# A change to a kernel

A Trainium2 kernel in Tile. Each change is traced through the code before it is run; then its result is given, and at the end why.

## The inputs

From the reference program:

~~~python
D_MODEL = 1024
BATCH = 1
SEQ = 512
DEPTH = 2
N_A = DEPTH // 2
N_B = DEPTH - N_A
MEM_LEN = 256
MEM_HEADS = 4
MEM_HEAD_DIM = D_MODEL // 8
MEM_WIDTH = MEM_HEADS * MEM_HEAD_DIM
CONV_DIM = D_MODEL
CONV_WIDTH = 3
FOX_HEADS = 8
FOX_HEAD_DIM = D_MODEL // FOX_HEADS
FOX_WIDTH = FOX_HEADS * FOX_HEAD_DIM
D_FF = ((8 * D_MODEL // 3 + 255) // 256) * 256
Q_BLOCK = 128
RMS_EPS = 1e-6
NEG_INF = float(np.finfo(np.float32).min)
kernel_name = 'yoco_shortconv_fox_macaron_memory'
_drawn_inputs = setup_inputs
def setup_inputs(seed: int = 0) -> dict:
    key = jax.random.key(seed)
    ks = jax.random.split(key, 20)
    f32 = jnp.float32
    def w(k, shape, fan_in):
        return jax.random.normal(k, shape, f32) * (fan_in ** -0.5)
    def gain(k, shape):
        return 1.0 + 0.02 * jax.random.normal(k, shape, f32)
    a_in_cols = 3 * CONV_DIM + MEM_WIDTH
    b_in_cols = FOX_WIDTH + MEM_WIDTH
    return {
        'x': jax.random.normal(ks[0], (BATCH, SEQ, D_MODEL), f32),
        'mem': jax.random.normal(ks[1], (BATCH, MEM_LEN, D_MODEL), f32),
        'ffn_norm': gain(ks[2], (DEPTH, 2, D_MODEL)),
        'ffn_w_gate_up': w(ks[3], (DEPTH, 2, D_MODEL, 2 * D_FF), D_MODEL),
        'ffn_w_down': w(ks[4], (DEPTH, 2, D_FF, D_MODEL), D_FF),
        'mix_norm': gain(ks[5], (DEPTH, D_MODEL)),
        'mem_norm': gain(ks[6], (D_MODEL,)),
        'mem_w_kv': w(ks[7], (DEPTH, D_MODEL, 2 * MEM_WIDTH), D_MODEL),
        'a_w_in': w(ks[8], (N_A, D_MODEL, a_in_cols), D_MODEL),
        'a_conv_w': w(ks[9], (N_A, CONV_WIDTH, CONV_DIM), CONV_WIDTH),
        'a_w_out': w(ks[10], (N_A, CONV_DIM + MEM_WIDTH, D_MODEL), CONV_DIM + MEM_WIDTH),
        'kv_norm': gain(ks[11], (D_MODEL,)),
        'w_kvf': w(ks[12], (D_MODEL, 2 * FOX_WIDTH + FOX_HEADS), D_MODEL),
        'b_f': jax.random.uniform(ks[13], (FOX_HEADS,), f32, minval=1.0, maxval=6.0),
        'b_w_q': w(ks[14], (N_B, D_MODEL, b_in_cols), D_MODEL),
        'b_w_out': w(ks[15], (N_B, FOX_WIDTH + MEM_WIDTH, D_MODEL), FOX_WIDTH + MEM_WIDTH),
        'final_norm': gain(ks[16], (D_MODEL,)),
    }
def setup_inputs(seed=0):
    import zlib
    import numpy as np
    out = dict(_drawn_inputs(seed))
    spreads = {}
    factors = {'ffn_norm': 3.481, 'mem_norm': 8.0, 'kv_norm': 8.0, 'final_norm': 2.856}
    for name, (base, spread) in spreads.items():
        noise = np.random.default_rng([zlib.crc32(name.encode()), seed]).standard_normal(out[name].shape)
        drawn = base * np.exp(spread * noise) if base else spread * noise
        out[name] = __import__('jax').numpy.asarray(drawn.astype(out[name].dtype))
    for name, factor in factors.items():
        out[name] = (out[name] * factor).astype(out[name].dtype)
    return out
~~~

## The kernel

This version passes the check below. Parts that the changes do not touch are left out, as marked.

~~~python
from contextlib import ExitStack
import numpy as np
import concourse.bass as bass
import concourse.tile as tile
from concourse import mybir
from concourse._compat import with_exitstack
F32 = mybir.dt.float32
F32R = mybir.dt.float32r
AF = mybir.ActivationFunctionType
ALU = mybir.AluOpType
AX = mybir.AxisListType
PSUM = bass.MemoryType.PSUM
P = 128
T = 512
D = 1024
# ... lines 16 to 22 stand in the diff
TB = T // P
EPS = 1e-6
SCALE = P**-0.5
NEG = -(2.0**126)
# ... lines 27 to 63 stand in the diff
            yield (
                self.nc.scalar.activation(hi[:, c], raw[:, c], AF.Copy),
                self.nc.vector.tensor_tensor(
                    out=lo[:, c], in0=raw[:, c], in1=hi[:, c].bitcast(F32), op=ALU.subtract
                ),
            )
# ... lines 70 to 78 stand in the diff
    nc = tc.nc
    cpool = ctx.enter_context(tc.tile_pool(name="cpool", bufs=1))
    wpool = ctx.enter_context(tc.tile_pool(name="wpool", bufs=2))
    spool = ctx.enter_context(tc.tile_pool(name="spool", bufs=1))
    small = ctx.enter_context(tc.tile_pool(name="small", bufs=4))
    ppool = ctx.enter_context(tc.tile_pool(name="ppool", bufs=1, space=PSUM))
    W = Weights(nc, wpool)
    count = [0]
# ... lines 87 to 97 stand in the diff
    cst = cpool.tile([P, NCONST], F32, name="cst")
    vec = cpool.tile([P, NVEC], F32, name="vec")
    epst = cpool.tile([P, 1], F32, name="epst")
    onesr, idr, maskr = (cpool.tile([P, P], F32R, name=s) for s in ("onesr", "idr", "maskr"))
# ... lines 102 to 111 stand in the diff
    def split_scaled(src, g, hi, lo):
        return nc.scalar.activation(hi, src, AF.Copy, scale=g), nc.vector.scalar_tensor_tensor(
            out=lo, in0=src, scalar=g, in1=hi.bitcast(F32), op0=ALU.mult, op1=ALU.subtract
        )
    class Stats:
        def __init__(self, n=T):
            self.n, self.ss, self.row, self.col = n, None, None, None
        def add(self, x, engine=nc.vector):
            sq = slot("t")
            i = nc.scalar.activation(sq, x, AF.Square)
            if self.ss is None:
                self.ss = sq
            else:
                engine.tensor_tensor(out=self.ss, in0=self.ss, in1=sq, op=ALU.add)
            return i
        def step1(self, c=None):
            c = c or slice(0, self.n)
            n = c.stop - c.start
            hi, lo = slot("t", F32R), slot("t", F32R)
            split(self.ss[:, c], hi[:, :n], lo[:, :n])
            tot = bank("aux")
            nc.tensor.matmul(tot[:, :n], onesr, hi[:, :n], start=True, stop=False)
            nc.tensor.matmul(tot[:, :n], onesr, lo[:, :n], start=False, stop=True)
            self.root = slot("t")
            nc.scalar.activation(self.root[:, :n], tot[:, :n], AF.Sqrt, bias=epst, scale=1.0 / D)
            self.row = small.tile([P, T], F32, tag="r", name=name("r"), bufs=2)
            for at in range(0, n, P):
                o = slice(at, at + P)
                nc.vector.reciprocal(self.row[:, o], self.root[:, o])
        def columns(self):
            nb = self.n // P
            ps = bank("aux")
            for b in range(nb):
                c = slice(b * P, (b + 1) * P)
                nc.tensor.transpose(ps[:, c], self.row[:, c], ident)
            self.col = small.tile([P, TB], F32, tag="rc", name=name("rc"))
            nc.scalar.activation(
                self.col[:, :nb], ps[:, : nb * P].rearrange("p (b c) -> p b c", c=P)[:, :, 0], AF.Copy
            )
    class Normed:
        def __init__(self, col):
            self.col, self.hi, self.lo = col, [None] * KD, [None] * KD
        def add(self, k, x):
# ... lines 155 to 168 stand in the diff
    plan_ffn(0)
    chunks(A["ain"])
    chunks(A["wout"][0])
    plan_ffn(1)
    plan_ffn(2)
    chunks(A["wqm"])
    chunks(A["wq"][:2])
    chunks(A["wout"][1, :2])
    chunks(A["wq"][2:])
    W.add(A["wf"], (KD * NH,))
# ... lines 179 to 185 stand in the diff
    nc.sync.dma_start(out=vec, in_=A["vec"])
    for i, t in enumerate(M):
        if i % 2 == 0:
            next(first)
        k = slice(2 * i, 2 * i + 2)
        nc.sync.dma_start(out=t.rearrange("p (a m) -> p a m", m=ML), in_=A["memT"][:, k, :])
    nc.vector.memset(epst, EPS)
    zero = slot(dt=F32R)
    nc.vector.memset(zero.bitcast(F32), 0.0)
    warm = bank()
    for _ in range(10):
        nc.tensor.matmul(warm, zero[:, :P], zero, start=True, stop=True)
    def block(w, i):
        return w[0][:, i * P : (i + 1) * P], w[1][:, i * P : (i + 1) * P]
    def project(nd, n=T, mid=None):
        w = W.next()
        ps = bank()
        for k in range(KD):
            if mid and k == 2:
                mid()
            mm3(ps[:, :n], *block(w, k), nd.hi[k], nd.lo[k], k == 0, k == KD - 1)
        return ps
    def project_tokens(nd, nb, mid={}):
        ps = [bank() for _ in range(nb)]
        for half in range(4):
            if half in mid:
                mid[half]()
            wh, wl = W.next()
            for b in range(nb):
                c = slice(b * P, (b + 1) * P)
                for i in range(2):
# ... lines 217 to 273 stand in the diff
            if d // per not in self.w:
                self.w[d // per] = W.next(ahead)
            if d not in self.ps:
                self.ps[d] = bank()
            for k in range(self.done[d], upto):
                wh, wl = block(self.w[d // per], d % per * self.nk + k)
                mm3(self.ps[d], wh, wl, *self.y[k], k == 0, k == self.nk - 1)
            self.done[d] = upto
# ... lines 282 to 292 stand in the diff
        t = slot("t")
        nc.vector.scalar_tensor_tensor(
            out=t, in0=ps, scalar=scalar, in1=r, op0=ALU.mult, op1=ALU.mult
        )
        q = parts()
        split(t, *q)
# ... lines 299 to 301 left out
    def pipeline(n, lead, project_, scores, turn, values, fill):
        fill = list(fill)
        def ahead(i):
            if i < n:
                project_(i)
            elif fill:
                fill.pop(0)()
        for i in range(lead):
            ahead(i)
        scores(0)
        for i in range(n):
            ahead(i + lead)
            if i:
                values(i - 1)
            turn(i)
            if i + 1 < n:
                scores(i + 1)
        while fill:
            fill.pop(0)()
        values(n - 1)
# ... lines 322 to 326 left out
    def mem_heads(q, mk, mv, y):
        es, pts = {}, {}
        def scores(h):
            nm, sums, e, pair = col4("nm"), col4("su"), [], None
            for b in range(TB):
# ... lines 332 to 337 left out
                if b % 2:
                    nc.vector.tensor_reduce(
                        out=nm[:, b - 1 : b + 1], in_=ps.rearrange("p (a m) -> p a m", m=ML),
                        axis=AX.X, op=ALU.max, negate=True,
# ... lines 342 to 365 left out
    mst, mn = Stats(ML), Normed(V_MEM)
# ... lines 367 to 370 left out
    for k in range(KD):
        if k % 4 == 0:
            in_order(next(w0))
        if k % 2 == 0:
            both = parts()
        c = slice(k % 2 * ML, (k % 2 + 1) * ML)
        mn.hi[k], mn.lo[k] = both[0][:, c], both[1][:, c]
        g = vec[:, V_MEM + k : V_MEM + k + 1]
        in_order(split_scaled(M[k // 2][:, c], g, mn.hi[k], mn.lo[k]))
    for i in w0:
        pass
    for _ in range(W.SPLIT):
        for pair in W.begin():
# ... lines 384 to 398 stand in the diff
        wait = []
        for h in range(MH):
            if l == 0 and h == 2:
                mem_stats()
            wait.append((h, project(mn, ML)))
# ... lines 404 to 410 stand in the diff
                vs = project_tokens(mn, 2, {1: mst.step1})
                mst.columns()
# ... lines 413 to 429 stand in the diff
            wait.append((h, project(nd, mid=st.step1 if h == 1 else None)))
            if h:
                for i, ps in wait:
                    q[i] = scaled(ps, SCALE, st.row)
                wait.clear()
        return project_
    def conv_channels(ch, pc, pu, pb):
        gc, v, acc = slot("t"), slot("t"), slot("t")
# ... lines 438 to 442 left out
        nc.scalar.activation(acc, v, AF.Copy, scale=w[2])
        for back, wi in ((1, w[1]), (2, w[0])):
# ... lines 445 to 448 left out
        nc.vector.tensor_tensor(out=gc, in0=pb, in1=rb, op=ALU.mult)
        nc.vector.tensor_tensor(out=gc, in0=gc, in1=acc, op=ALU.mult)
        yt.append(parts())
        split(gc, *yt[-1])
    q, ym, yt, early = {}, {}, [], []
    def conv_early():
        early.append(project(nd))
# ... lines 456 to 477 stand in the diff
    st2.columns()
    rkv, rkvc = st2.row, st2.col
    wf = W.next()
    psf = bank("aux")
    for k in range(KD):
        m = slice(k * NH, (k + 1) * NH)
        mm3(psf[:NH, :], wf[0][:, m], wf[1][:, m], kvn.hi[k], kvn.lo[k], k == 0, k == KD - 1)
    z, e, w1, lw, dw, rw = (slot("t")[:NH, :] for _ in range(6))
# ... lines 486 to 496 left out
    cT, cp = slot("t"), slot(dt=F32R)
    nc.vector.memset(cT[:32, :], 0.0)
    nc.vector.memset(e, 1.0)
    nc.vector.tensor_tensor_scan(out=cT[:NH, :], data0=e, data1=z, initial=0.0, op0=ALU.mult, op1=ALU.add)
    nc.scalar.activation(cp[:32, :], cT[:32, :], AF.Copy)
    nc.vector.tensor_tensor(
        out=cp[32:64, :], in0=cT[:32, :], in1=cp[:32, :].bitcast(F32), op=ALU.subtract
    )
# ... lines 505 to 511 stand in the diff
    for b in range(TB):
        nc.tensor.transpose(
            pq[:, b * NH : (b + 1) * NH], cT[:NH, b * P : (b + 1) * P], ident[:NH, :NH]
        )
    cq = small.tile([P, TB, NH], F32, tag="cq", name="cq", bufs=1)
    nc.scalar.activation(cq.rearrange("p b h -> p (b h)"), pq[:, : TB * NH], AF.Copy)
    nc.scalar.activation(idr, ident, AF.Copy)
    nc.scalar.activation(maskr, cst[:, C_MASK : C_MASK + P], AF.Copy)
    nc.scalar.activation(selr, cst[:64, C_SEL:], AF.Copy)
    project_values(1)
    yt, kk, vv, es, pts = {}, {}, {}, {}, {}
    S_AT = [(1, 0), (2, 0), (1, P), (0, 0)]
    P_AT = [(0, 0), (1, 0), (2, 0), (1, 3 * P)]
# ... lines 525 to 527 left out
    def scores(h):
# ... lines 529 to 534 left out
        mx, nm, sums = col4("mx"), col4("nm"), col4("su")
        ps, t = [bank() for _ in range(3)], [slot("t") for _ in range(3)]
        es[h] = [None] * TB
        for blocks in ((3,), (0, 2), (1,)):
            at = []
# ... lines 540 to 556 left out
    def turn(h):
# ... lines 558 to 565 left out
        for i in range(3):
            for b in range(TB):
                if P_AT[b][0] == i:
                    for q in range(b, TB):
                        at = P_AT[b][1] + (q - b) * P
# ... lines 571 to 573 left out
            c = slice(0, WIDTH[i])
            split(pt[i][:, c], pts[h][i][0][:, c], pts[h][i][1][:, c])
    def values(h):
        ps = bank()
        for b in range(TB):
            i, at = P_AT[b]
            c = slice(at, at + T - b * P)
# ... lines 581 to 587 stand in the diff
            lambda: (op.run(0, 5), op.run(1, 5, 1)),
            lambda: (op.run(0, 6), op.run(2, 6, 0)),
# ... lines 590 to 596 stand in the diff
            self.st = st
            self.xg = [[slot() for _ in range(KD // 2)] for _ in range(2)]
            tc.keep_in_program_order(nc.scalar.activation(self.small("warm")[:, :1], epst, AF.Sqrt))
        def small(self, s):
            return small.tile([P, 2], F32, tag=s, name=name(s), bufs=2)
        def gain(self, d, y, h):
            n = self.N
            nc.scalar.activation(
                self.xg[h][d // 2][:, d % 2 * n : (d % 2 + 1) * n], y[:, h * n : (h + 1) * n], AF.Copy,
                scale=vec[:, V_FIN + d : V_FIN + d + 1],
            )
# ... lines 608 to 632 stand in the diff
                diag[h] = slot("t")
                nc.vector.tensor_tensor(
                    out=diag[h][:, :n].rearrange("p (b c) -> p b c", c=P),
                    in0=ident.unsqueeze(1).to_broadcast([P, 2, P]),
# ... lines 637 to 643 stand in the diff
                row[h] = slot("t")
                nc.scalar.activation(row[h][:, :n], rb[:, :n], AF.Copy)
            def results(h, engines):
                for i, engine in enumerate(engines):
                    o = slot("t").rearrange("p (a t) -> p a t", t=n)
                    engine.tensor_tensor(
                        out=o, in0=self.xg[h][i].rearrange("p (a t) -> p a t", t=n),
                        in1=row[h][:, :n].unsqueeze(1).to_broadcast([P, 2, n]), op=ALU.mult,
# ... lines 652 to 666 stand in the diff
        k, n = w.shape[-2] // P, w.shape[-1] // P
        v = w.reshape(*w.shape[:-2], k, P, n, P)
        return np.moveaxis(v, (-2, -3), (-4, -3))
    def pairs(t, per):
        n = t.shape[0]
        v = t.reshape(n // per, per, *t.shape[1:])
        return np.ascontiguousarray(np.moveaxis(v, 1, 2)).reshape(n // per, P, -1)
    def moving(w):
        n = w.shape[1] // T
        v = w.reshape(2, 4, P, n, T).transpose(3, 0, 2, 1, 4)
        return np.ascontiguousarray(v).reshape(2 * n, P, 4 * T)
    def cols(v):
        return np.asarray(v).reshape(-1, P).T
    g = {}
# ... lines 681 to 689 stand in the diff
    )
    t = tiles(a["a_w_in"][0])
    order = [24, 25, 26, 27] + [i for c in range(KD) for i in (8 + c, 16 + c, c)]
# ... lines 693 to 699 stand in the diff
    g["wf"] = np.ascontiguousarray(kvf[:, 2 * D :].reshape(KD, P, NH).transpose(1, 0, 2)).reshape(P, -1)
    tk, tq = tiles(kvf[:, :D]), tiles(a["b_w_q"][0])
    g["wqm"] = pairs(tq[NH:], 2)
    g["wk"], g["wq"] = pairs(tk, 2), pairs(tq[:NH], 2)
    vec = np.zeros((P, NVEC), f)
    vec[:, V_FFN : V_FFN + 32] = cols(a["ffn_norm"])
    vec[:, V_MIX : V_MIX + 16] = cols(a["mix_norm"])
    vec[:, V_MEM : V_MEM + 8] = cols(a["mem_norm"])
# ... lines 708 to 713 left out
    cst[:, C_ID : C_ID + P] = np.eye(P)
    cst[:, C_ONE : C_ONE + P] = 1.0
    cst[:, C_MASK : C_MASK + P] = np.where(np.triu(np.ones((P, P)), 1) > 0, NEG, 0.0)
    cst[np.arange(NH), C_SEL + np.arange(NH)] = 1.0
    cst[32 + np.arange(NH), C_SEL + np.arange(NH)] = 1.0
    g["cst"] = cst
    return g
def kernel(**inputs):
# ... lines 722 to 728 stand in the diff
        arrays[f"in_{k}"] = v
        aps[k] = nc.dram_tensor(
            f"in_{k}", v.shape, mybir.dt.from_np(v.dtype), kind="ExternalInput"
        ).ap()
    out = nc.dram_tensor("out_0", (P, KD, T), F32, kind="ExternalOutput").ap()
# ... lines 734 to 738 left out
~~~

## The check

Each version is built for the chip and then run in the instruction-level simulator with its race detector on. The run must end, and the outputs must be finite and agree with the reference within bounds. A version can fail by a data race, a semaphore race, a deadlock, NaN or inf, wrong values, a read of memory that it has not written, or a refusal by the build. The simulator fills memory that was never written with NaN and refuses most reads of bytes that still belong to an earlier tile. Tile gives a tile its slot at its first write; tiles of one tag take their slots in the order in which the code first writes them, while other ready work may be reordered; a deadlock over slots is found when the kernel is built. The race detector takes semaphore waits and drains, with what follows from them, as order. Queue order serves between TensorE's matmuls and transposes, except in the row-tile case below; on another engine it does not order a compute instruction's write after an earlier compute instruction's read, whatever the distance. It also counts as data races, when nothing orders them, two engines on one PSUM bank and 32-partition quadrant, reads included; two matmuls from different row tiles of one tiling mode into one bank and quadrant; and two Pool instructions in which different Q7 cores both read or both write the same 16 partitions, the cores being counted from each operand's start partition. A wait on an engine's compute instruction covers its earlier compute instructions. Most reads of SBUF or PSUM bytes last written under another tensor's name are refused, padding included.

## Change 1, to the kernel above

~~~diff
--- before.py
+++ after.py
@@ -16,7 +16,10 @@
 KD = D // P
 FF = 2816
 NF = FF // P
-HALVES = [(0, 11), (11, 22)]
+H = T // 2
+KP = KD // 2
+BY_PAIRS = [k for d in range(KP) for k in (d, d + KP)]
+GROUPS = [(0, 3), (3, 6), (6, 9), (9, 11)]
 ML = 256
 MH = 4
 NH = 8
@@ -27,37 +30,72 @@
 V_FFN, V_MIX, V_MEM, V_KV, V_FIN, V_CONV, V_BF, NVEC = 0, 32, 48, 56, 64, 72, 96, 97
 C_ID, C_ONE, C_MASK, C_SEL, NCONST = 0, 128, 256, 384, 392
 class Weights:
-    LOAD, SPLIT = 3, 2
+    LOAD, SUMS, SPLIT = 8, 5, 2
     def __init__(self, nc, pool):
         self.nc, self.pool = nc, pool
-        self.todo, self.raw, self.parts = [], {}, {}
-        self.loaded = self.split = self.used = 0
+        self.units, self.parts = [], {}
+        self.loaded = self.summed = self.split = self.used = 0
     def add(self, ap, widths=(1024, 1024), step=1024):
         at = 0
         for w in widths:
-            self.todo.append((ap[:, at : at + w], step))
+            self.units.append(({"ap": ap[:, at : at + w], "step": step}, None))
             at += w
         assert at == ap.shape[1]
+    def block(self, ap):
+        item = {"ap": ap, "w": ap.shape[1] // 4}
+        return [(item, q) for q in range(4)]
+    def tile(self, tag, dt=F32, bufs=4):
+        n = self.count = getattr(self, "count", 0) + 1
+        return self.pool.tile([P, 1024], dt, tag=tag, name=f"{tag}{n}", bufs=bufs)
     def load(self):
-        n = self.loaded
+        item, q = self.units[self.loaded]
         self.loaded += 1
-        ap, step = self.todo[n]
-        w = ap.shape[1]
-        self.raw[n] = self.pool.tile([P, 1024], F32, tag="wr", name=f"wr{n}", bufs=4)
-        for a in range(0, w, step):
-            c = slice(a, min(a + step, w))
-            self.nc.sync.dma_start(out=self.raw[n][:, c], in_=ap[:, c])
-            yield
+        if q is None:
+            ap, step = item["ap"], item["step"]
+            w = ap.shape[1]
+            item["raw"] = self.tile("wr")
+            for a in range(0, w, step):
+                c = slice(a, min(a + step, w))
+                self.nc.sync.dma_start(out=item["raw"][:, c], in_=ap[:, c])
+                yield
+        elif "r" not in item:
+            w = item["w"]
+            item["r"] = [self.tile("wr") for _ in range(2)]
+            for r, a in zip(item["r"], (0, 2 * w)):
+                self.nc.sync.dma_start(out=r[:, : 2 * w], in_=item["ap"][:, a : a + 2 * w])
+    def load_to(self, n):
+        while self.loaded < min(len(self.units), n):
+            for _ in self.load():
+                pass
+    def sums(self):
+        item, q = self.units[self.summed]
+        self.summed += 1
+        if q is None or "s" in item:
+            return
+        self.load_to(self.summed)
+        w, (r0, r1) = item["w"], item["r"]
+        a11, a12, a22, a21 = r0[:, :w], r0[:, w : 2 * w], r1[:, :w], r1[:, w : 2 * w]
+        item["s"] = sa, sb = [self.tile("ws") for _ in range(2)]
+        tt = self.nc.gpsimd.tensor_tensor
+        tt(out=sa[:, :w], in0=a21, in1=a22, op=ALU.add)
+        tt(out=sa[:, w : 2 * w], in0=sa[:, :w], in1=a11, op=ALU.subtract)
+        tt(out=sb[:, :w], in0=a12, in1=sa[:, w : 2 * w], op=ALU.subtract)
+        tt(out=sb[:, w : 2 * w], in0=a11, in1=a21, op=ALU.subtract)
+    def sums_to(self, n):
+        while self.summed < min(len(self.units), n):
+            self.sums()
     def begin(self):
         i = self.split
         self.split += 1
-        while self.loaded < min(len(self.todo), i + 1 + self.LOAD):
-            for _ in self.load():
-                pass
-        ap, step = self.todo[i]
-        w, raw = ap.shape[1], self.raw.pop(i)
-        hi = self.pool.tile([P, 1024], F32R, tag="wh", name=f"wh{i}", bufs=3)
-        lo = self.pool.tile([P, 1024], F32R, tag="wl", name=f"wl{i}", bufs=3)
+        item, q = self.units[i]
+        self.load_to(i + 1)
+        if q is None:
+            step, raw, w = item["step"], item["raw"], item["ap"].shape[1]
+        else:
+            self.sums_to(i + 1)
+            w = item["w"] * (1 if q == 3 else 2)
+            step, raw = w, (item["r"][0], *item["s"], item["r"][1])[q]
+        hi, lo = self.tile("wh", F32R, 4), self.tile("wl", F32R, 4)
         self.parts[i] = (hi, lo)
         for a in range(0, w, step):
             c = slice(a, min(a + step, w))
@@ -70,9 +108,11 @@
     def next(self, ahead=SPLIT):
         i = self.used
         self.used += 1
-        while self.split < min(len(self.todo), i + 1 + ahead):
+        while self.split < min(len(self.units), i + 1 + ahead):
             for _ in self.begin():
                 pass
+        self.load_to(i + 1 + self.LOAD)
+        self.sums_to(i + 1 + self.SUMS)
         return self.parts.pop(i)
 @with_exitstack
 def model(ctx: ExitStack, tc: tile.TileContext, A, out):
@@ -87,11 +127,20 @@
     def name(s):
         count[0] += 1
         return f"{s}_{count[0]}"
-    SLOTS = {"s": 66, "t": 12}
+    SLOTS = {"s": 58, "t": 16}
     def slot(tag="s", dt=F32):
         return spool.tile([P, T], dt, tag=tag, name=name(tag), bufs=SLOTS[tag])
     def parts(tag="s"):
         return slot(tag, F32R), slot(tag, F32R)
+    def keep(tile_):
+        d = tc.dram_tile([P, T], F32, name=name("kept"))
+        r = tile_.dtype == F32R
+        nc.sync.dma_start(out=d, in_=tile_.bitcast(F32) if r else tile_)
+        def back(tag="s"):
+            t = slot(tag, tile_.dtype)
+            nc.sync.dma_start(out=t.bitcast(F32) if r else t, in_=d)
+            return t
+        return back
     def bank(tag="mm", n=T):
         bufs = {"mm": 7, "aux": 1}[tag]
         return ppool.tile([P, n], F32, tag=tag, name=name(tag), bufs=bufs)
@@ -102,10 +151,10 @@
     selr = cpool.tile([64, NH], F32R, name="selr")
     ident = cst[:, C_ID : C_ID + P]
     ones = cst[:, C_ONE : C_ONE + P]
-    def mm3(ps, wh, wl, xh, xl, first, last):
-        nc.tensor.matmul(ps, wh, xh, start=first, stop=False)
-        nc.tensor.matmul(ps, wh, xl, start=False, stop=False)
-        nc.tensor.matmul(ps, wl, xh, start=False, stop=last)
+    def mm3(ps, wh, wl, xh, xl, first, last, more=False):
+        nc.tensor.matmul(ps, wh, xh, start=first, stop=False, skip_group_check=more)
+        nc.tensor.matmul(ps, wh, xl, start=False, stop=False, skip_group_check=more)
+        nc.tensor.matmul(ps, wl, xh, start=False, stop=last, skip_group_check=more)
     def split(src, hi, lo):
         nc.scalar.activation(hi, src, AF.Copy)
         nc.vector.tensor_tensor(out=lo, in0=src, in1=hi.bitcast(F32), op=ALU.subtract)
@@ -155,14 +204,68 @@
             self.hi[k], self.lo[k] = parts()
             g = vec[:, self.col + k : self.col + k + 1]
             split_scaled(x, g, self.hi[k], self.lo[k])
+    class Quad:
+        def __init__(self, b1, b2, whole=False):
+            ts = slot("t"), slot("t")
+            b11, b12, b21, b22 = b1[:, :H], b1[:, H:], b2[:, :H], b2[:, H:]
+            t1, t2, t3, t4 = ts[0][:, :H], ts[0][:, H:], ts[1][:, :H], ts[1][:, H:]
+            tt = nc.gpsimd.tensor_tensor
+            tt(out=t1, in0=b12, in1=b11, op=ALU.subtract)
+            tt(out=t2, in0=b22, in1=t1, op=ALU.subtract)
+            tt(out=t4, in0=b21, in1=t2, op=ALU.subtract)
+            tt(out=t3, in0=b22, in1=b12, op=ALU.subtract)
+            self.of = {}
+            self.two(b11, "B11")
+            self.four(b2, "B21", "B22")
+            self.four(ts[0], "T1", "T2")
+            self.four(ts[1], "T3", "T4")
+            if whole:
+                self.two(b12, "B12")
+        def two(self, src, n):
+            q = slot(dt=F32R)
+            split(src, q[:, :H], q[:, H:])
+            self.of[n] = (q[:, :H], q[:, H:])
+        def four(self, src, n, m):
+            q = parts()
+            split(src, *q)
+            self.of[n] = tuple(x[:, :H] for x in q)
+            self.of[m] = tuple(x[:, H:] for x in q)
+    class Quads:
+        def __init__(self, col):
+            self.col, self.x, self.quads = col, {}, [None] * KP
+        def add(self, k, x):
+            g = vec[:, self.col + k : self.col + k + 1]
+            self.x[k] = slot("t")
+            nc.scalar.activation(self.x[k], x, AF.Copy, scale=g)
+            k %= KP
+            if k in self.x and k + KP in self.x:
+                self.quads[k] = Quad(self.x.pop(k), self.x.pop(k + KP))
     def chunks(ap):
         for i in range(ap.shape[0]):
             W.add(ap[i])
-    def plan_ffn(n):
-        for a, b in HALVES:
-            chunks(A["gu"][n, a:b])
-            for d in range(KD):
-                W.add(A["dn"][n, d][:, a * P : b * P], (6 * P, 5 * P))
+    def by_two(items):
+        for a in range(0, len(items), 2):
+            pair = [W.block(ap) for ap in items[a : a + 2]]
+            for q in range(4):
+                W.units += [u[q] for u in pair]
+    def order_ffn(pair, down):
+        pair(0)
+        for i, (a, b) in enumerate(GROUPS):
+            for p in range(a + 1, b):
+                pair(p)
+            if i + 1 < len(GROUPS):
+                pair(b)
+            down(i)
+    def plan_ffn(n, last=False):
+        def down(i):
+            items = [A[f"dn{i}"][n, d] for d in range(KP)]
+            if last and i == len(GROUPS) - 1:
+                by_two(items[:2])
+                W.units += W.block(items[2])
+                W.add(A["dnl"], (1024,))
+            else:
+                by_two(items)
+        order_ffn(lambda p: by_two([A["gu"][n, 2 * p], A["gu"][n, 2 * p + 1]]), down)
     W.add(A["mkv"][0, 0], step=512)
     chunks(A["mkv"][0, 1:])
     chunks(A["mkv"][1])
@@ -179,7 +282,7 @@
     chunks(A["wv"])
     chunks(A["wk"])
     chunks(A["wout"][1, 2:])
-    plan_ffn(3)
+    plan_ffn(3, last=True)
     X = [slot() for _ in range(KD)]
     M = [slot() for _ in range(KD // 2)]
     first = W.load()
@@ -217,57 +320,139 @@
                     k, m = 2 * half + i, slice(i * T, (i + 1) * T)
                     mm3(ps[b], nd.hi[k][:, c], nd.lo[k][:, c], wh[:, m], wl[:, m], k == 0, k == KD - 1)
         return ps
-    def ffn(n, x, nd, st, cols, fresh=False, last=None):
-        nst, nxt = Stats(), [Normed(c) for c in cols]
+    UNITS = [("B11", "B21"), ("T1", "T2"), ("B22", "T3"), ("T4",)]
+    def products(items, quads, early=()):
+        nk = len(quads)
+        banks = [{} for _ in items]
+        late = [k for k in range(nk) if k not in early]
+        held = []
+        def product(b, ps, w, half, n, ks):
+            for k in ks:
+                c = slice((half * nk + k) * P, (half * nk + k + 1) * P)
+                begins = n in ("B11", "B21", "T1")
+                first = begins and k == (early or late)[0]
+                mm3(ps[:, :H], w[0][:, c], w[1][:, c], *quads[k].of[n], first, k == late[-1], not begins)
+        at = {"B11": ("x", "x1"), "B21": ("y", "y"), "T1": ("z", "z1"), "T2": ("x", "x2"),
+              "B22": ("z", "z2"), "T3": ("x", "x3"), "T4": ("x", "x4")}
+        for u, names in enumerate(UNITS):
+            for it, b in zip(items, banks):
+                w = W.next()
+                for half, n in enumerate(names):
+                    bank_, said = at[n]
+                    if n in ("B11", "B21", "T1"):
+                        b[bank_] = bank()
+                    if u == 0 and early:
+                        product(b, b[bank_], w, half, n, early)
+                        held.append((it, b, b[bank_], w, half, n, said))
+                    else:
+                        product(b, b[bank_], w, half, n, range(nk))
+                        it(said, b[bank_][:, :H])
+            if u == 0 and early:
+                for it, b, ps, w, half, n, said in held:
+                    product(b, ps, w, half, n, late)
+                    it(said, ps[:, :H])
+    def ffn(n, x, quads, st, cols, last=None):
+        nst, nxt = Stats(), [c() for c in cols]
         new = list(x)
-        for h, (a, b) in enumerate(HALVES):
-            m = b - a
-            hid = []
-            for j in range(m):
-                begin = st.row is None
-                pg, pu = project(nd), project(nd, mid=st.step1 if begin else None)
-                t = slot("t")
-                nc.vector.tensor_tensor(out=t, in0=pg, in1=st.row, op=ALU.mult)
-                nc.scalar.activation(t, t, AF.Silu)
-                nc.vector.tensor_tensor(out=t, in0=pu, in1=t, op=ALU.mult)
-                hid.append(parts())
-                split(t, *hid[-1])
-            end = h == len(HALVES) - 1
+        hidden, quad = {}, {}
+        def gated(j):
+            g, h = slot("t"), slot("t")
+            def read(said, ps):
+                if said in ("x1", "x2"):
+                    nc.scalar.activation(g[:, :H] if said == "x1" else g[:, H:], ps, AF.Copy)
+                elif said in ("y", "z2"):
+                    o = g[:, :H] if said == "y" else g[:, H:]
+                    nc.vector.tensor_tensor(out=o, in0=ps, in1=o, op=ALU.add)
+                    if said == "z2":
+                        nc.vector.tensor_tensor(out=g, in0=g, in1=st.row, op=ALU.mult)
+                        nc.scalar.activation(g, g, AF.Silu)
+                        nc.gpsimd.tensor_tensor(out=g, in0=g, in1=st.row, op=ALU.mult)
+                elif said == "z1":
+                    nc.scalar.activation(h[:, H:], ps, AF.Copy)
+                elif said == "x3":
+                    nc.vector.tensor_tensor(out=h[:, H:], in0=ps, in1=h[:, H:], op=ALU.add)
+                    nc.vector.tensor_tensor(out=h[:, H:], in0=h[:, H:], in1=g[:, H:], op=ALU.mult)
+                else:
+                    nc.vector.tensor_tensor(out=h[:, :H], in0=ps, in1=g[:, :H], op=ALU.mult)
+                    hidden[j] = h
+            return read
+        def pair(p):
+            its = [gated(2 * p), gated(2 * p + 1)]
+            if p == 0:
+                first = its[0]
+                def its0(said, ps):
+                    if said == "x1":
+                        st.step1()
+                    first(said, ps)
+                its[0] = its0
+            products(its, quads, (0, 1) if p == 0 else ())
+        def combine(p):
+            whole = last and p >= GROUPS[-1][0]
+            quad[p] = Quad(hidden.pop(2 * p), hidden.pop(2 * p + 1), whole)
+        def added(d):
+            where = {"x1": (d, 0), "y": (d, 0), "z1": (d + KP, 1), "x2": (d, 1), "z2": (d, 1),
+                     "x3": (d + KP, 1), "x4": (d + KP, 0)}
+            def read(said, ps):
+                k, h = where[said]
+                c = slice(h * H, (h + 1) * H)
+                x = new[k][:, c]
+                nc.vector.scalar_tensor_tensor(
+                    out=x, in0=ps, scalar=0.5, in1=x, op0=ALU.mult, op1=ALU.add
+                )
+            return read
+        def out(d):
+            for k in (d, d + KP):
+                for q in nxt:
+                    q.add(k, new[k])
+                nst.add(new[k])
+                if last:
+                    last.add(k, new[k])
+        def down(i):
+            a, b = GROUPS[i]
+            end = i == len(GROUPS) - 1
+            for p in range(a, b):
+                if p not in quad:
+                    combine(p)
+            qs = [quad.pop(p) for p in range(a, b)]
             if end and last:
                 last.begin(nst)
-            for d in range(KD):
-                w = [W.next(), W.next(1)]
-                t = slot("t")
-                y = slot() if fresh and h == 0 else new[d]
-                def product(ps, c, mid={}):
-                    for f in range(m):
-                        if f in mid:
-                            mid[f]()
-                        hi, lo = hid[f]
-                        mm3(ps[:, c], *block(w[f // 6], f % 6), hi[:, c], lo[:, c], f == 0, f == m - 1)
-                def add(ps, c):
-                    nc.vector.scalar_tensor_tensor(
-                        out=t[:, c], in0=ps[:, c], scalar=0.5, in1=st.row[:, c], op0=ALU.mult, op1=ALU.mult
-                    )
-                    nc.vector.tensor_tensor(out=y[:, c], in0=new[d][:, c], in1=t[:, c], op=ALU.add)
-                if end and last and d == KD - 1:
-                    last.finish(y, product, add)
-                    break
-                ps = bank()
-                product(ps, slice(0, T))
-                add(ps, slice(0, T))
+            early = range(len(qs) - 1) if end else ()
+            for d in (0, 2):
+                if end and last and d == 2:
+                    products([added(2)], qs)
+                    out(2)
+                    last_tiles(qs)
+                    return
+                products([added(d), added(d + 1)], qs, early if d == 0 else ())
                 if end:
-                    for q in nxt:
-                        q.add(d, y)
-                    nst.add(y)
-                    if last:
-                        last.add(d, y)
-                new[d] = y
+                    out(d)
+                    out(d + 1)
+            if not end:
+                combine(b)
+        def last_tiles(qs):
+            w, n = W.next(), 2 * len(qs)
+            def product(i, ps, h, mid={}):
+                for f in range(n):
+                    if f in mid:
+                        mid[f]()
+                    o = (i * n + f) * P
+                    x = qs[f // 2].of[("B11", "B12", "B21", "B22")[f % 2 * 2 + h]]
+                    mm3(ps, w[0][:, o : o + P], w[1][:, o : o + P], *x, f == 0, f == n - 1)
+            def add(y, ps, c):
+                nc.vector.scalar_tensor_tensor(
+                    out=y[:, c], in0=ps, scalar=0.5, in1=y[:, c], op0=ALU.mult, op1=ALU.add
+                )
+            last.finish((KP - 1, KD - 1), new, product, add)
+        def pairs(p):
+            pair(p)
+            if not any(p == b for _, b in GROUPS) and p != GROUPS[-1][1] - 1:
+                combine(p)
+        order_ffn(pairs, down)
         return new, nst, nxt
     class OutProj:
         def __init__(self, x, y, nk, cols=None):
             self.x, self.y, self.nk, self.cols = x, y, nk, cols
-            self.st, self.nxt = Stats(), [Normed(c) for c in cols or []]
+            self.st, self.nxt = Stats(), [c() for c in cols or []]
             self.w, self.ps, self.done = {}, {}, [0] * KD
         def run(self, d, upto, ahead=Weights.SPLIT):
             per = KD // self.nk
@@ -282,11 +467,12 @@
         def finish(self):
             for d in range(KD):
                 self.run(d, self.nk)
-                x = self.x[d]
+                k = d if self.nk == MH else BY_PAIRS[d]
+                x = self.x[k]
                 nc.vector.tensor_tensor(out=x, in0=x, in1=self.ps[d], op=ALU.add)
                 if self.cols is not None:
                     for q in self.nxt:
-                        q.add(d, x)
+                        q.add(k, x)
                     self.st.add(x)
             return self.st, self.nxt
     def scaled(ps, scalar, r):
@@ -384,15 +570,16 @@
             in_order(pair)
     nc.sync.dma_start(out=cst, in_=A["cst"])
     nc.scalar.activation(onesr, ones, AF.Copy)
-    st, nd = Stats(), Normed(V_FFN)
+    st, quads = Stats(), Quads(V_FFN)
     def mem_stats():
         for t in M:
             tc.keep_in_program_order(mst.add(t, nc.gpsimd))
         ss = slot("t")
         nc.gpsimd.tensor_tensor(out=ss[:, :ML], in0=mst.ss[:, :ML], in1=mst.ss[:, ML:], op=ALU.add)
         mst.ss = ss
-    def next_x(k):
-        nd.add(k, X[k])
+    def next_x(i):
+        k = BY_PAIRS[i]
+        quads.add(k, X[k])
         st.add(X[k], nc.gpsimd)
     mk, mv = [[None] * MH for _ in range(2)], [[], []]
     for l in range(2):
@@ -404,7 +591,7 @@
             if l == 0 and h < MH - 1:
                 continue
             if l == 0:
-                for k in range(KD):
+                for k in BY_PAIRS:
                     dma = nc.sync.dma_start(out=X[k], in_=A["xT"][:, k, :])
                     if k == 0:
                         tc.keep_in_program_order(dma)
@@ -413,17 +600,21 @@
             for i, ps in wait:
                 t, both = slot("t"), slot(dt=F32R)
                 nc.vector.tensor_tensor(out=t[:, :ML], in0=ps[:, :ML], in1=mst.row[:, :ML], op=ALU.mult)
-                mk[l][i] = (both[:, :ML], both[:, ML:])
-                split(t[:, :ML], *mk[l][i])
+                split(t[:, :ML], both[:, :ML], both[:, ML:])
+                mk[l][i] = keep(both)
             wait = []
             if l == 1:
                 next_x(h)
         if l:
             vs = project_tokens(mn, 2, {i: lambda k=MH + i: next_x(k) for i in range(4)})
         for b, ps in enumerate(vs):
-            mv[l].append(parts())
-            split_scaled(ps, mst.col[:, b : b + 1], *mv[l][-1])
-    X, st, (nd,) = ffn(0, X, nd, st, [V_MIX])
+            q = parts()
+            split_scaled(ps, mst.col[:, b : b + 1], *q)
+            mv[l].append([keep(x) for x in q])
+    def mem_back(l):
+        k = [back() for back in mk[l]]
+        return [(x[:, :ML], x[:, ML:]) for x in k], [tuple(back() for back in q) for q in mv[l]]
+    X, st, (nd,) = ffn(0, X, quads.quads, st, [lambda: Normed(V_MIX)])
     def queries(q, nd, st):
         wait = []
         def project_(h):
@@ -456,22 +647,22 @@
         if len(early) == 3:
             conv_channels(0, *early)
     pipeline(
-        MH, 3, queries(q, nd, st), *mem_heads(q, mk[0], mv[0], ym), [conv_early] * 4
+        MH, 3, queries(q, nd, st), *mem_heads(q, *mem_back(0), ym), [conv_early] * 4
     )
     for ch in range(1, KD):
         pc = early[3] if ch == 1 else project(nd)
         conv_channels(ch, pc, project(nd), project(nd))
     OutProj(X, ym, MH).finish()
-    st, (nd,) = OutProj(X, yt, KD, [V_FFN + 8]).finish()
-    X, st, (nd,) = ffn(1, X, nd, st, [V_FFN + 16])
-    X0, st2 = X, st
-    X, st, (nd,) = ffn(2, X, nd, st2, [V_MIX + 8], fresh=True)
+    st, (quads,) = OutProj(X, yt, KD, [lambda: Quads(V_FFN + 8)]).finish()
+    X, st2, (quads,) = ffn(1, X, quads.quads, st, [lambda: Quads(V_FFN + 16)])
+    X0 = [keep(x) for x in X]
+    X, st, (nd,) = ffn(2, X, quads.quads, st2, [lambda: Normed(V_MIX + 8)])
     q, ym, Q, kvn = {}, {}, {}, Normed(V_KV)
     def fox_query():
         Q[len(Q)] = scaled(project(nd), SCALE, st.row)
-    pipeline(MH, 3, queries(q, nd, st), *mem_heads(q, mk[1], mv[1], ym), [fox_query] * 4)
+    pipeline(MH, 3, queries(q, nd, st), *mem_heads(q, *mem_back(1), ym), [fox_query] * 4)
     for k in range(KD):
-        kvn.add(k, X0[k])
+        kvn.add(k, X0[k]("t"))
     OutProj(X, ym, MH).finish()
     for _ in range(4):
         fox_query()
@@ -505,7 +696,9 @@
     V = []
     def project_values(n):
         for b, ps in enumerate(project_tokens(kvn, TB)):
-            V.append(slot())
+            if b % 2 == 0:
+                v = W.tile("ws")
+            V.append(v[:, b % 2 * T : (b % 2 + 1) * T])
             nc.scalar.activation(V[-1], ps, AF.Copy, scale=rkvc[:, b : b + 1])
     project_values(0)
     pq = bank("aux")
@@ -581,7 +774,7 @@
             mm3(ps[:, b * P :], *block(vv[h], b), pts[h][i][0][:, c], pts[h][i][1][:, c], b == 0, b == TB - 1)
         yt[h] = parts()
         split(ps, *yt[h])
-    op = OutProj(X, yt, KD, [V_FFN + 24])
+    op = OutProj(X, yt, KD, [lambda: Quads(V_FFN + 24)])
     pipeline(
         NH, 2, keys, scores, turn, values,
         [
@@ -590,7 +783,7 @@
             lambda: (op.run(1, 6), [op.run(d, 7) for d in range(3)]),
         ],
     )
-    st, (nd,) = op.finish()
+    st, (quads,) = op.finish()
     class Last:
         N = T // 2
         def begin(self, st):
@@ -608,25 +801,27 @@
         def add(self, d, y):
             for h in range(2):
                 self.gain(d, y, h)
-        def columns(self, tot, x, at, first):
+        def columns(self, tot, x, at, first=False, last=False):
             for b in range(2):
                 nc.tensor.matmul(
                     tot[:, b : b + 1], x[:, at + b * P : at + (b + 1) * P], ones[:, 0:1],
-                    start=first and b == 0, stop=not first and b == 1,
+                    start=first and b == 0, stop=last and b == 1,
                 )
-        def finish(self, y, product, add):
+        def finish(self, ks, x, product, add):
             n = self.N
             cs = [slice(0, n), slice(n, T)]
-            ps, tot, sq, diag, row = [bank(), bank()], [None] * 2, [None] * 2, [None] * 2, [None] * 2
+            tot, sq, diag, row = [None] * 2, [None] * 2, [None] * 2, [None] * 2
             def before(h):
                 tot[h] = bank()
-                self.columns(tot[h], self.st.ss, h * n, True)
-            def squares(h):
-                add(ps[h], cs[h])
+                self.columns(tot[h], self.st.ss, h * n, first=True)
                 sq[h] = slot("t")
-                nc.scalar.activation(sq[h][:, :n], y[:, cs[h]], AF.Square)
+            def squares(h, i, ps):
+                y = x[ks[i]]
+                add(y, ps[:, :n], cs[h])
+                nc.scalar.activation(sq[h][:, i * n : (i + 1) * n], y[:, cs[h]], AF.Square)
             def sums(h):
-                self.columns(tot[h], sq[h], 0, False)
+                for i in range(2):
+                    self.columns(tot[h], sq[h], i * n, last=i == 1)
                 root, r = self.small("root"), self.small("rinv")
                 nc.scalar.activation(root, tot[h][:, :2], AF.Sqrt, bias=epst, scale=1.0 / D)
                 nc.vector.reciprocal(r, root)
@@ -637,7 +832,8 @@
                     in1=r.unsqueeze(2).to_broadcast([P, 2, P]),
                     op=ALU.mult,
                 )
-                self.gain(KD - 1, y, h)
+                for k in ks:
+                    self.gain(k, x[k], h)
             def rows(h):
                 rb = bank()
                 nc.tensor.matmul(rb[:, :n], ones, diag[h][:, :n], start=True, stop=True)
@@ -652,15 +848,20 @@
                     )
                     nc.sync.dma_start(out=out[:, 2 * i : 2 * i + 2, cs[h]], in_=o)
             v, g = nc.vector, nc.gpsimd
-            product(ps[0], cs[0], {9: lambda: before(0)})
-            squares(0)
-            product(ps[1], cs[1], {1: lambda: before(1), 4: lambda: sums(0), 7: lambda: rows(0)})
-            squares(1)
+            for h in range(2):
+                for i in range(2):
+                    ps = bank()
+                    mid = {2: lambda h=h: before(h)} if i == 0 else {}
+                    if h == 1 and i == 1:
+                        mid = {0: lambda: sums(0)}
+                    product(i, ps[:, :n], h, mid)
+                    squares(h, i, ps)
+            rows(0)
             results(0, [v, g, g, v])
             sums(1)
             rows(1)
             results(1, [v, v, v, g])
-    ffn(3, X, nd, st, [], last=Last())
+    ffn(3, X, quads.quads, st, [], last=Last())
 def laid_out(a):
     f = np.float32
     def tiles(w):
@@ -681,9 +882,18 @@
     g["xT"] = np.ascontiguousarray(a["x"][0].T.reshape(KD, P, T).transpose(1, 0, 2))
     g["memT"] = np.ascontiguousarray(a["mem"][0].T.reshape(KD, P, ML).transpose(1, 0, 2))
     gu = tiles(a["ffn_w_gate_up"].reshape(4, D, 2 * FF))
-    gu = np.stack([gu[:, :NF], gu[:, NF:]], axis=3)
-    g["gu"] = np.ascontiguousarray(gu).reshape(4, NF, P, 2048)
-    g["dn"] = np.ascontiguousarray(tiles(a["ffn_w_down"].reshape(4, FF, D))).reshape(4, KD, P, FF)
+    gate, up = gu[:, :NF], gu[:, NF:]
+    def blocks(a11, a12, a22, a21):
+        v = np.concatenate([a11, a12, a22, a21], axis=-2)
+        return np.ascontiguousarray(v).reshape(*v.shape[:-2], -1)
+    g["gu"] = blocks(gate[..., :KP, :], gate[..., KP:, :], up[..., KP:, :], up[..., :KP, :])
+    dn = tiles(a["ffn_w_down"].reshape(4, FF, D))
+    for i, (p, q) in enumerate(GROUPS):
+        f1, f2 = slice(2 * p, 2 * q, 2), slice(2 * p + 1, 2 * q, 2)
+        m1, m2 = dn[:, :KP], dn[:, KP:]
+        g[f"dn{i}"] = blocks(m1[..., f1, :], m1[..., f2, :], m2[..., f2, :], m2[..., f1, :])
+    rest = slice(2 * GROUPS[-1][0], NF)
+    g["dnl"] = np.concatenate([dn[3, k][:, rest].reshape(P, -1) for k in (KP - 1, KD - 1)], axis=1)
     mkv = a["mem_w_kv"]
     g["mkv"] = np.stack(
         [np.concatenate([pairs(tiles(mkv[l][:, :T]), 2), moving(mkv[l][:, T:])]) for l in range(2)]
@@ -693,7 +903,7 @@
     g["ain"] = pairs(t[order], 2)
     def outw(w):
         t = tiles(w)
-        return np.concatenate([pairs(t[:, :, KD:], 4), pairs(t[:, :, :KD], 2)])
+        return np.concatenate([pairs(t[:, :, KD:], 4), pairs(t[BY_PAIRS][:, :, :KD], 2)])
     g["wout"] = np.stack([outw(a["a_w_out"][0]), outw(a["b_w_out"][0])])
     kvf = a["w_kvf"]
     g["wv"] = moving(kvf[:, D : 2 * D])
@@ -722,7 +932,7 @@
     import concourse.bacc as bacc
     from concourse.bass_utils import run_bass_kernel_spmd
     given = laid_out({k: np.asarray(v) for k, v in inputs.items()})
-    nc = bacc.Bacc("TRN2", target_bir_lowering=False, num_devices=1)
+    nc = bacc.Bacc("TRN2", target_bir_lowering=False, num_devices=1, dynamic_dma_scratch_size=2048)
     arrays, aps = {}, {}
     for k, v in given.items():
         v = np.ascontiguousarray(v)
~~~

### Trace

1. Inventory, in diff order.
- Constants: H=256, KP=4, BY_PAIRS, GROUPS of 3, 3, 3 and 2 pairs.
- `Weights`: tag "ws" (4), "wh"/"wl" 3→4, LOAD 8, SUMS 5, block items read by Pool sums.
- SLOTS "s" 66→58, "t" 12→16; `keep` through DRAM; `mm3` gets `more`.
- `Quad`, `Quads`, new `plan_ffn`, `products`, `ffn`, `last_tiles`.
- `OutProj` takes BY_PAIRS order.
- mk, mv and X0 go through DRAM; V moves to "ws".
- `Last` handles two tiles; `laid_out` makes gu, dn0..3, dnl and permuted wout; DMA scratch is 2048.

2. Does the block algebra close? Weights are S1=A21+A22, S2=S1−A11, S4=A12−S2, S3=A11−A21. Activations are T1=B12−B11, T2=B22−T1, T4=B21−T2, T3=B22−B12.
- x1=A11B11 and y=A12B21, so C11=x1+y.
- x2=x1+S2T2, and z1=S1T1, z2=z1+S4B22, so C12=x2+z2.
- x3=x2+S3T3, so C22=x3+z1.
- x4=x3+A22T4, with T4 already negated, so C21=x4.

These are Winograd's identities. `added` sends x1,y to (d,0), x2,z2 to (d,1), x3,z1 to (d+4,1) and x4 to (d+4,0), which agrees.

3. `gated`: g first half is x1+y and second half is x2+z2. Then g is multiplied by row, passed through Silu and multiplied by row again. h[:,H:] = (x3+z1)·g and h[:,:H] = x4·g. T3 is processed after B22, so g is final. The second factor replaces the row factor that the old down projection applied. Consistent.

4. Data layout. `tiles` gives [n,P,k,P]. gu per tile is A11,A12,A22,A21 with w=512; r0 holds A11,A12 and r1 holds A22,A21, as `sums` unpacks them. For q=3 only w columns of r1 are split, giving A22. dn0 has 1536 columns, w=384; dn3 has 1024, w=256. Column `(half*nk+k)*P` with nk=4, 3 or 2 matches. dnl is 2·4·128=1024.

5. Queue order of units. `by_two` emits q0 of both items, then q1, q2, q3; `products` loops over u and then the items. Pairs run 0,1,2,3, down 0, 4,5,6, down 1, 7,8,9, down 2, 10, down 3, in both plan and run through the same `order_ffn`. For the last call, items 0,1 go by two, item 2 alone, then dnl; `down` consumes exactly that. Quads: p=3, 6, 9 are combined after the previous down, and 10 at the start of down(3). None is missing.

6. PSUM flags. Could a second start erase x1? `begins` is true only for B11, B21 and T1, and start needs k=(early or late)[0]. With early=(0,1), the late call has k=2,3 and never starts. T2 starts nothing and accumulates over bits set by B11 on columns 0..255. By the Trainium skill's PSUM page, a matmul without first_mm adds where the bit is set, and the hardware allows a synchronised mid-group read. ACT reads x1 before PE adds T2, a same-bank pair that Tile serialises.

7. Bank count: two items with x,y need 4 banks, then z adds 2 while the y banks free; 7 "mm" banks exist. `step1` uses aux. In `finish`, ps and tot for two halves stay below 7.

8. "s" slots. A Quad takes 1+2+2+2=7. In a middle group: X 8, input quads 28, three hidden quads 21, total 57 of 58. combine(3) takes 7 more after down(0), whose matmuls precede it and release them. At an end: 8+14+28=50. Final FFN: 8+16+8 for xg. `finish` into quads: yt 16+X 8+28=52. Start: X 8, M 4, mn 8, zero 1, quads 28=49 plus transient kept tiles. The attention phases lose eight each: layer 1 memory in the conv phase, X0 in the query phase, V in the fox phase. That matches 66−58.

9. "wr" has 4 buffers and LOAD is 8. Do loads of plain units ahead deadlock? Loads i+5.. wait for a slot whose readers are splits of older units; those need only loaded data and a "wh" slot freed by earlier matmuls. No reader depends on a "wr" tile beyond those of its own pair of items, and unready loads do not stop ready work. For block units eight units need just four tiles.

10. "ws": four V tiles against four sum tiles. The first ffn3 sum follows eight wout units. W.next for d=0,1,2 reaches sums only up to the eighth wout unit (j+5). d=3 first reaches an ffn3 block, and that call is in `finish`, after the pipeline. V's readers are in left-out lines, yet they belong to head work that cannot need ffn3 weights. No cycle.

11. "wh"/"wl": the early branch holds units 0 and 1 while splits reach unit 3, making four live. `op.run` holds three at most with reduced lookahead. Closed by bufs=4.

12. Space in bytes with 32-byte padding. cpool 3584; wpool 4·4·4096=65536; spool 74·2048=151552; printed small tiles about 4928. Sum 225600. The SBUF page gives 224 KiB active; less 2048 this is about 227,200, leaving about 1,600. Old: 209216 of about 212,800. Growth is 16384 against 14336 more room. Left-out small tiles decide the remainder; printed ones are 32 bytes per column tile. The printed lines give no overflow. Printed DMAs all come from sync, so the smaller software ring loses no user.

13. `keep`: the DMA writes the whole tile before the back DMA reads the same DRAM tile; Tile tracks that. F32R is bitcast on both ends, as the zero tile already is. X0 is saved before ffn(2) changes X in place; the WAR is tracked. `tc.dram_tile` itself is not shown elsewhere, a small uncertainty.

14. Pool operands: sums, Quad and g·row are all SBUF, start partition 0, so each core reads its own partitions. V, ts, h and g halves are all written before their reads.

15. `last_tiles`: f maps to hidden 18+f, with B1 for even and B2 for odd, half h; B12 exists since `whole` holds for p≥9. `before(h)` runs at f=2, `squares` fills both halves of sq, sums(0) runs after both. gain covers 3 and 7, with the other six from `out`. wout is permuted only for the KD part, and `finish` uses BY_PAIRS only there.

16. Weighing: no certain fault appears. The riskiest new access is the accumulation onto x after x1 was read; `first = begins and k == (early or late)[0]` keeps a second start off it. Residual risk lies in the tight SBUF total and in Winograd rounding against unseen bounds, though three-pass products keep the errors small. The forecast is that the version passes.

Verdict before the run: it passes the check (chance of passing: 80 in 100).

### Result

The version passed the check. It also gave the right result on a Trainium2 chip.

## Why change 1 passed

A near version deadlocked:

~~~text
DeadlockException: Deadlock detected!
Tile s_146_1065 (needed by I-1067, InstTensorTensor from kernel.py::151) is waiting for a slot of tag 's' of pool 'spool' (bufs=58); all of that tag's slots are held by s_100_680, s_101_683, s_102_684, s_103_687, s_104_688, s_111_739, s_112_742, s_113_743, s_114_746, s_115_747, s_116_750, s_117_751, s_119_773, s_120_774, s_121_777, s_122_778, s_140_1053, s_141_1056, s_142_1057, s_143_1060, s_144_1061, s_145_1064, s_1_77, s_2_78, s_3_79, s_42_401, s_44_406, s_46_411, s_48_416, s_49_420, s_4_80, s_50_421, s_51_424, s_52_425, s_55_462, s_5_81, s_60_504, s_64_516, s_65_519, s_66_520, s_67_523, s_6 [cut]
[cut]
~~~

From that version to this one (the hunks that bear on the fault; 4 others are left out):

~~~diff
--- before.py
+++ after.py
@@ -128,9 +128,18 @@
         count[0] += 1
         return f"{s}_{count[0]}"
-    SLOTS = {"s": 58, "t": 10}
+    SLOTS = {"s": 58, "t": 16}
     def slot(tag="s", dt=F32):
         return spool.tile([P, T], dt, tag=tag, name=name(tag), bufs=SLOTS[tag])
     def parts(tag="s"):
         return slot(tag, F32R), slot(tag, F32R)
+    def keep(tile_):
+        d = tc.dram_tile([P, T], F32, name=name("kept"))
+        r = tile_.dtype == F32R
+        nc.sync.dma_start(out=d, in_=tile_.bitcast(F32) if r else tile_)
+        def back(tag="s"):
+            t = slot(tag, tile_.dtype)
+            nc.sync.dma_start(out=t.bitcast(F32) if r else t, in_=d)
+            return t
+        return back
     def bank(tag="mm", n=T):
         bufs = {"mm": 7, "aux": 1}[tag]
@@ -591,6 +601,6 @@
                 t, both = slot("t"), slot(dt=F32R)
                 nc.vector.tensor_tensor(out=t[:, :ML], in0=ps[:, :ML], in1=mst.row[:, :ML], op=ALU.mult)
-                mk[l][i] = (both[:, :ML], both[:, ML:])
-                split(t[:, :ML], *mk[l][i])
+                split(t[:, :ML], both[:, :ML], both[:, ML:])
+                mk[l][i] = keep(both)
             wait = []
             if l == 1:
@@ -599,6 +609,10 @@
             vs = project_tokens(mn, 2, {i: lambda k=MH + i: next_x(k) for i in range(4)})
         for b, ps in enumerate(vs):
-            mv[l].append(parts())
-            split_scaled(ps, mst.col[:, b : b + 1], *mv[l][-1])
+            q = parts()
+            split_scaled(ps, mst.col[:, b : b + 1], *q)
+            mv[l].append([keep(x) for x in q])
+    def mem_back(l):
+        k = [back() for back in mk[l]]
+        return [(x[:, :ML], x[:, ML:]) for x in k], [tuple(back() for back in q) for q in mv[l]]
     X, st, (nd,) = ffn(0, X, quads.quads, st, [lambda: Normed(V_MIX)])
     def queries(q, nd, st):
@@ -634,5 +648,5 @@
             conv_channels(0, *early)
     pipeline(
-        MH, 3, queries(q, nd, st), *mem_heads(q, mk[0], mv[0], ym), [conv_early] * 4
+        MH, 3, queries(q, nd, st), *mem_heads(q, *mem_back(0), ym), [conv_early] * 4
     )
     for ch in range(1, KD):
@@ -642,16 +656,12 @@
     st, (quads,) = OutProj(X, yt, KD, [lambda: Quads(V_FFN + 8)]).finish()
     X, st2, (quads,) = ffn(1, X, quads.quads, st, [lambda: Quads(V_FFN + 16)])
-    kept = [tc.dram_tile([P, T], F32, name=f"kept{k}") for k in range(KD)]
-    for k in range(KD):
-        nc.sync.dma_start(out=kept[k], in_=X[k])
+    X0 = [keep(x) for x in X]
     X, st, (nd,) = ffn(2, X, quads.quads, st2, [lambda: Normed(V_MIX + 8)])
     q, ym, Q, kvn = {}, {}, {}, Normed(V_KV)
     def fox_query():
         Q[len(Q)] = scaled(project(nd), SCALE, st.row)
-    pipeline(MH, 3, queries(q, nd, st), *mem_heads(q, mk[1], mv[1], ym), [fox_query] * 4)
+    pipeline(MH, 3, queries(q, nd, st), *mem_heads(q, *mem_back(1), ym), [fox_query] * 4)
     for k in range(KD):
-        x0 = slot("t")
-        nc.sync.dma_start(out=x0, in_=kept[k])
-        kvn.add(k, x0)
+        kvn.add(k, X0[k]("t"))
     OutProj(X, ym, MH).finish()
     for _ in range(4):
~~~

The change breaks most easily on the "s" slots of the first FFN. There X holds 8 and the four input quads hold 28, 7 each. Had both layers' memory keys and values stayed in SBUF, they would hold 16 more: `mk` 4 and `mv` 4 per layer. That makes 52 of 58, leaving 6 for the first hidden `Quad`, which needs 7.

The near version's message fits: `s_140` to `s_145` are held, and `s_146`, wanted by an InstTensorTensor, waits. It is likely the seventh tile, the `lo` half of the T3/T4 split. The quad's slots free only after `down(0)`, which needs this quad.

`mk[l][i] = keep(both)` and `mv[l].append([keep(x) for x in q])` close it: each tile's last SBUF reader in code order is a DMA to DRAM, and `mem_back` takes new slots just before each attention phase. The peak is then 8+28+21=57, and `combine(b)` comes after `down(i)`. Both versions already saved X0 in DRAM.

The rule, that a slot must be free by a tile's first write, comes from the stated check and the message. Whether the near version's other differences ("t" at 10 and the four hunks left out) would fail by themselves is not run.

The trace in hindsight. Step 8 decided it, with the right peak of 57 of 58. It lists "layer 1 memory in the conv phase" but never counts the 16 slots of both layers in the first FFN, which `keep` removes. Step 16 names PSUM accumulation as the riskiest access instead; the near version broke on slots.

Step 9: "for block units eight units need just four tiles" holds only when the window starts on a pair boundary. From inside a pair, eight units can touch four items, so eight "wr" tiles; the waiting loads are covered by that step's first argument.

Steps 10 and 12 leaned on left-out lines. The pass settles the V readers, the SBUF total, the scratch size, `tc.dram_tile` and the rounding doubt.

To carry over. When a change enlarges the working set of one phase, count the slots of its tag there, including tiles made earlier and read only later. Compare what is left with what the next object needs before anything can free a slot.
